# Residual step after w_mix_out: the first two column blocks of the new residual rows are transposed through DMA planes, with a new schedule of deferred steps

A Trainium2 kernel in Tile, reviewed for correctness before it was run.

## The reference

~~~python
import jax, jax.numpy as jnp
from jax import lax
import numpy as np
D_MODEL = 2048
BATCH = 1
SEQ = 256
DEPTH = 1
N_MEM = 256
RET_HEADS = 8
RET_QK_DIM = 128
RET_V_DIM = 256
D_RET_QK = RET_HEADS * RET_QK_DIM
D_RET_V = RET_HEADS * RET_V_DIM
RET_CHUNK = 128
RNN_WIDTH = D_MODEL
RNN_BLOCKS = 16
RNN_BLOCK = RNN_WIDTH // RNN_BLOCKS
RNN_CONV = 4
RG_C = 8.0
XA_HEADS = 4
XA_HEAD_DIM = D_MODEL // XA_HEADS
D_FF = 5632
FFN_CONV = 3
ROPE_BASE = 10000.0
NORM_EPS = 1e-6
GN_EPS = 1e-5
MAX_POS_OFFSET = 1024
kernel_name = "hybrid_retention_rglru_gated_merge"
def rmsnorm(x, w):
    xf = x.astype(jnp.float32)
    y = xf * lax.rsqrt(jnp.mean(xf * xf, axis=-1, keepdims=True) + NORM_EPS)
    return (y * w.astype(jnp.float32)).astype(x.dtype)
def rotary(x, positions):
    d = x.shape[-1]
    half = d // 2
    inv_freq = ROPE_BASE ** (-jnp.arange(0, half, dtype=jnp.float32) * 2.0 / d)
    ang = positions.astype(jnp.float32)[..., None] * inv_freq
    cos = jnp.cos(ang)[:, :, None, :].astype(x.dtype)
    sin = jnp.sin(ang)[:, :, None, :].astype(x.dtype)
    x1, x2 = x[..., :half], x[..., half:]
    return jnp.concatenate([x1 * cos - x2 * sin, x2 * cos + x1 * sin], axis=-1)
def causal_dwconv(x, w, bias):
    k, c = w.shape
    y = lax.conv_general_dilated(
        x, w[:, None, :].astype(x.dtype), window_strides=(1,), padding=((k - 1, 0),),
        dimension_numbers=("NWC", "WIO", "NWC"), feature_group_count=c)
    return y + bias.astype(x.dtype)
def chunkwise_retention(q, k, v):
    dtype = v.dtype
    q = q.astype(jnp.float32)
    k = k.astype(jnp.float32)
    v = v.astype(jnp.float32)
    b, s, h, dk = q.shape
    dv = v.shape[-1]
    n = RET_CHUNK
    c = s // n
    log_gamma = jnp.log1p(-(2.0 ** (-5.0 - jnp.arange(h, dtype=jnp.float32))))
    idx = jnp.arange(n, dtype=jnp.float32)
    rel = idx[:, None] - idx[None, :]
    causal = rel >= 0
    d_intra = jnp.where(causal[None], jnp.exp(log_gamma[:, None, None] * jnp.where(causal, rel, 0.0)[None]), 0.0)
    q_decay = jnp.exp(log_gamma[None, :] * (idx[:, None] + 1.0))
    k_decay = jnp.exp(log_gamma[None, :] * (n - 1.0 - idx[:, None]))
    chunk_decay = jnp.exp(log_gamma * n)
    qc = q.reshape(b, c, n, h, dk)
    kc = k.reshape(b, c, n, h, dk)
    vc = v.reshape(b, c, n, h, dv)
    scores = jnp.einsum("bcnhd,bcmhd->bchnm", qc, kc) * d_intra
    inner = jnp.einsum("bchnm,bcmhe->bcnhe", scores, vc)
    kv = jnp.einsum("bcmhd,bcmhe->bchde", kc * k_decay[None, None, :, :, None], vc)
    def step(state, kv_c):
        return state * chunk_decay[None, :, None, None] + kv_c, state
    init = jnp.zeros((b, h, dk, dv), jnp.float32)
    _, prev = lax.scan(step, init, jnp.moveaxis(kv, 1, 0))
    prev = jnp.moveaxis(prev, 0, 1)
    cross = jnp.einsum("bcnhd,bchde->bcnhe", qc * q_decay[None, None, :, :, None], prev)
    return (inner + cross).reshape(b, s, h, dv).astype(dtype)
def head_groupnorm(x, w):
    xf = x.astype(jnp.float32)
    mu = jnp.mean(xf, axis=-1, keepdims=True)
    xc = xf - mu
    var = jnp.mean(xc * xc, axis=-1, keepdims=True)
    y = xc * lax.rsqrt(var + GN_EPS) * w.astype(jnp.float32).reshape(x.shape[2], x.shape[3])
    return y.astype(x.dtype)
def rg_lru(xr, w_a, b_a, w_x, b_x, lam):
    b, s, w = xr.shape
    xb = xr.reshape(b, s, RNN_BLOCKS, RNN_BLOCK)
    gate_r = jax.nn.sigmoid(jnp.einsum("bsgi,gij->bsgj", xb, w_a).reshape(b, s, w) + b_a)
    gate_i = jax.nn.sigmoid(jnp.einsum("bsgi,gij->bsgj", xb, w_x).reshape(b, s, w) + b_x)
    log_a = -RG_C * gate_r.astype(jnp.float32) * jax.nn.softplus(-lam.astype(jnp.float32))
    a = jnp.exp(log_a)
    u = jnp.sqrt(-jnp.expm1(2.0 * log_a)) * (gate_i * xr).astype(jnp.float32)
    def combine(left, right):
        a_l, b_l = left
        a_r, b_r = right
        return a_l * a_r, a_r * b_l + b_r
    _, hseq = lax.associative_scan(combine, (a, u), axis=1)
    return hseq.astype(xr.dtype)
def memory_cross_attention(hn, mem_n, w_q, w_k, w_v, w_o):
    b, s, _ = hn.shape
    m = mem_n.shape[1]
    q = (hn @ w_q).reshape(b, s, XA_HEADS, XA_HEAD_DIM)
    k = (mem_n @ w_k).reshape(b, m, XA_HEADS, XA_HEAD_DIM)
    v = (mem_n @ w_v).reshape(b, m, XA_HEADS, XA_HEAD_DIM)
    logits = jnp.einsum("bshd,bmhd->bhsm", q, k).astype(jnp.float32) * (XA_HEAD_DIM ** -0.5)
    p = jax.nn.softmax(logits, axis=-1).astype(v.dtype)
    o = jnp.einsum("bhsm,bmhd->bshd", p, v).reshape(b, s, D_MODEL)
    return o @ w_o
def conv_gated_ffn(hn, w_up, conv_w, conv_b, w_down):
    up = causal_dwconv(hn @ w_up, conv_w, conv_b)
    gate, val = jnp.split(up, 2, axis=-1)
    return (jax.nn.silu(gate) * val) @ w_down
def setup_inputs(seed: int = 0) -> dict:
    key = jax.random.key(seed)
    ks = jax.random.split(key, 32)
    f32 = jnp.float32
    d_in = 2 * D_RET_QK + 2 * D_RET_V + 2 * RNN_WIDTH + 2 * D_MODEL
    def dense(k, shape, fan_in, scale=1.0):
        return jax.random.normal(k, shape, f32) * (scale * fan_in ** -0.5)
    def gain(k, shape):
        return 1.0 + 0.02 * jax.random.normal(k, shape, f32)
    def bias(k, shape):
        return 0.01 * jax.random.normal(k, shape, f32)
    u = jax.random.uniform(ks[10], (DEPTH, RNN_WIDTH), f32, 0.9, 0.999)
    start = jax.random.randint(ks[2], (BATCH, 1), 0, MAX_POS_OFFSET, dtype=jnp.int32)
    return {
        "x": jax.random.normal(ks[0], (BATCH, SEQ, D_MODEL), f32),
        "mem": jax.random.normal(ks[1], (BATCH, N_MEM, D_MODEL), f32),
        "positions": start + jnp.arange(SEQ, dtype=jnp.int32)[None, :],
        "norm_mix_w": gain(ks[3], (DEPTH, D_MODEL)),
        "w_in": dense(ks[4], (DEPTH, D_MODEL, d_in), D_MODEL),
        "ret_gn_w": gain(ks[5], (DEPTH, D_RET_V)),
        "rnn_conv_w": dense(ks[6], (DEPTH, RNN_CONV, RNN_WIDTH), RNN_CONV),
        "rnn_conv_b": bias(ks[7], (DEPTH, RNN_WIDTH)),
        "rg_w_a": dense(ks[8], (DEPTH, RNN_BLOCKS, RNN_BLOCK, RNN_BLOCK), RNN_BLOCK),
        "rg_b_a": bias(ks[9], (DEPTH, RNN_WIDTH)),
        "rg_w_x": dense(ks[11], (DEPTH, RNN_BLOCKS, RNN_BLOCK, RNN_BLOCK), RNN_BLOCK),
        "rg_b_x": bias(ks[12], (DEPTH, RNN_WIDTH)),
        "rg_lambda": jnp.log(u) - jnp.log1p(-u),
        "w_proj_ret": dense(ks[13], (DEPTH, D_RET_V, D_MODEL), D_RET_V),
        "w_proj_rnn": dense(ks[14], (DEPTH, RNN_WIDTH, D_MODEL), RNN_WIDTH),
        "w_mix_out": dense(ks[15], (DEPTH, D_MODEL, D_MODEL), D_MODEL, 0.5),
        "norm_xa_w": gain(ks[16], (DEPTH, D_MODEL)),
        "norm_mem_w": gain(ks[17], (DEPTH, D_MODEL)),
        "xa_w_q": dense(ks[18], (DEPTH, D_MODEL, D_MODEL), D_MODEL),
        "xa_w_k": dense(ks[19], (DEPTH, D_MODEL, D_MODEL), D_MODEL),
        "xa_w_v": dense(ks[20], (DEPTH, D_MODEL, D_MODEL), D_MODEL),
        "xa_w_o": dense(ks[21], (DEPTH, D_MODEL, D_MODEL), D_MODEL, 0.5),
        "norm_ffn_w": gain(ks[22], (DEPTH, D_MODEL)),
        "ffn_w_up": dense(ks[23], (DEPTH, D_MODEL, 2 * D_FF), D_MODEL),
        "ffn_conv_w": dense(ks[24], (DEPTH, FFN_CONV, 2 * D_FF), FFN_CONV),
        "ffn_conv_b": bias(ks[25], (DEPTH, 2 * D_FF)),
        "ffn_w_down": dense(ks[26], (DEPTH, D_FF, D_MODEL), D_FF, 0.5),
        "final_norm_w": gain(ks[27], (D_MODEL,)),
    }
def reference(x, mem, positions, norm_mix_w, w_in, ret_gn_w, rnn_conv_w, rnn_conv_b,
              rg_w_a, rg_b_a, rg_w_x, rg_b_x, rg_lambda, w_proj_ret, w_proj_rnn, w_mix_out,
              norm_xa_w, norm_mem_w, xa_w_q, xa_w_k, xa_w_v, xa_w_o,
              norm_ffn_w, ffn_w_up, ffn_conv_w, ffn_conv_b, ffn_w_down, final_norm_w):
    b, s, _ = x.shape
    sizes = [D_RET_QK, D_RET_QK, D_RET_V, D_RET_V, RNN_WIDTH, RNN_WIDTH, D_MODEL, D_MODEL]
    offsets = [int(o) for o in np.cumsum(sizes)[:-1]]
    h = x
    for l in range(DEPTH):
        hn = rmsnorm(h, norm_mix_w[l])
        q, k, v, g_ret, xr, yr, g_a, g_b = jnp.split(hn @ w_in[l], offsets, axis=-1)
        q = rotary(q.reshape(b, s, RET_HEADS, RET_QK_DIM), positions)
        k = rotary(k.reshape(b, s, RET_HEADS, RET_QK_DIM), positions) * (RET_QK_DIM ** -0.5)
        v = v.reshape(b, s, RET_HEADS, RET_V_DIM)
        ret = head_groupnorm(chunkwise_retention(q, k, v), ret_gn_w[l]).reshape(b, s, D_RET_V)
        ret_out = jax.nn.silu(g_ret) * ret
        xr = causal_dwconv(xr, rnn_conv_w[l], rnn_conv_b[l])
        hr = rg_lru(xr, rg_w_a[l], rg_b_a[l], rg_w_x[l], rg_b_x[l], rg_lambda[l])
        rnn_out = jax.nn.gelu(yr) * hr
        merged = (jax.nn.sigmoid(g_a) * (ret_out @ w_proj_ret[l])
                  + jax.nn.sigmoid(g_b) * (rnn_out @ w_proj_rnn[l]))
        h = h + merged @ w_mix_out[l]
        hn = rmsnorm(h, norm_xa_w[l])
        mem_n = rmsnorm(mem, norm_mem_w[l])
        h = h + memory_cross_attention(hn, mem_n, xa_w_q[l], xa_w_k[l], xa_w_v[l], xa_w_o[l])
        hn = rmsnorm(h, norm_ffn_w[l])
        h = h + conv_gated_ffn(hn, ffn_w_up[l], ffn_conv_w[l], ffn_conv_b[l], ffn_w_down[l])
    return rmsnorm(h, final_norm_w)
_drawn_inputs = setup_inputs
def setup_inputs(seed=0):
    import zlib
    import numpy as np
    out = dict(_drawn_inputs(seed))
    spreads = {}
    factors = {'norm_mix_w': 7.754,
     'ret_gn_w': 8.0,
     'rnn_conv_b': 8.0,
     'rg_b_a': 39.434,
     'rg_b_x': 29.796,
     'norm_xa_w': 8.0,
     'norm_mem_w': 8.0,
     'norm_ffn_w': 20.173,
     'ffn_conv_b': 40.672,
     'final_norm_w': 7.972}
    for name, (base, spread) in spreads.items():
        noise = np.random.default_rng([zlib.crc32(name.encode()), seed]).standard_normal(out[name].shape)
        drawn = base * np.exp(spread * noise) if base else spread * noise
        out[name] = __import__('jax').numpy.asarray(drawn.astype(out[name].dtype))
    for name, factor in factors.items():
        out[name] = (out[name] * factor).astype(out[name].dtype)
    return out
~~~

## The kernel before

This version passed the check below.

Parts that the change does not touch are left out, as marked.

~~~python
from contextlib import ExitStack
import numpy as np
import concourse.bass as bass
import concourse.tile as tile
from concourse import mybir
from concourse._compat import with_exitstack
F32 = mybir.dt.float32
F32R = mybir.dt.float32r
I32 = mybir.dt.int32
U16 = mybir.dt.uint16
AF = mybir.ActivationFunctionType
ALU = mybir.AluOpType
AX = mybir.AxisListType
P = 128
D = 2048
S = 256
NT = D // P
HEADS = 8
DK = 128
DV = 256
XH = 4
XD = D // XH
FF = 5632
NF = FF // P
BW = 512
KC = 4
KH = 2
RAW_BUFS = 6
PART_BUFS = 3
AHEAD = 2
WARM = 8
URGENT = 5
EPS = 1e-6
GN_EPS = 1e-5
FF_PARTS = [4, 4, 3]
O_Q, O_K, O_V, O_G = 0, 1024, 2048, 4096
O_XR, O_YR, O_GA, O_GB = 6144, 8192, 10240, 12288
C_ID, C_INVF, C_SIGN, C_DEC = 0, 128, 129, 130
C_WIDTH = 130 + HEADS * S
# ... lines 40 to 84 left out
def residual_plan(w):
    return [(w, 0, NT) + tuple(b * BW for b in bs) for bs in RESIDUAL[w]]
RESIDUAL = {"w_mix_out": ((0, 1), (2,), (3,)), "xa_w_v": ((0, 1), (2,), (3,)), "xa_w_o": ((0, 1), (2, 3))}
PAIR_UNITS = [
# ... lines 89 to 143 left out
):
    nc = tc.nc
    act, dve, pe, pool, sp = nc.scalar, nc.vector, nc.tensor, nc.gpsimd, nc.sync
    cp = ctx.enter_context(tc.tile_pool(name="cp", bufs=1))
    wp = ctx.enter_context(tc.tile_pool(name="wp", bufs=2))
    bp = ctx.enter_context(tc.tile_pool(name="bp", bufs=24))
    tp = ctx.enter_context(tc.tile_pool(name="tp", bufs=10))
    sp_ = ctx.enter_context(tc.tile_pool(name="sp", bufs=2))
    pm = ctx.enter_context(tc.tile_pool(name="pm", bufs=3, space=bass.MemoryType.PSUM))
    px = ctx.enter_context(tc.tile_pool(name="px", bufs=2, space=bass.MemoryType.PSUM))
    dp = ctx.enter_context(tc.tile_pool(name="dp", bufs=1, space=bass.MemoryType.DRAM))
# ... lines 155 to 158 left out
    def big(shape, dt=F32, s="b"):
        return bp.tile(shape, dt, tag="big", name=nm(s))
    def tmp(s="t"):
        return tp.tile([P, 2, S], F32, tag="tmp", name=nm(s))
    def acc():
        return pm.tile([P, 2, BW], F32, tag="acc", name=nm("acc"))
    def small(shape=(P, 2, S)):
        return px.tile(list(shape), F32, tag="sm", name=nm("sm"))
# ... lines 167 to 173 left out
    pa = cp.tile([P, P], F32, name="pa")
    pb = cp.tile([P, 80], F32, name="pb")
    pf = cp.tile([P, 4, NF2], F32, name="pf")
    act.dma_start(out=pa[:, 0:16], in_=by_feature[:, 0:16])
    cid = cp.tile([P, C_DEC], F32, name="cid")
# ... lines 179 to 181 left out
    ones = cp.tile([P, P], F32, name="ones")
    dve.memset(ones, 1.0)
    mhalf = cp.tile([P, 8], F32, name="mhalf")
    dve.memset(mhalf, -0.5)
    early = sp_.tile([P, 1], F32, tag="pt3", bufs=2, name="early")
    act.activation(early, ones[:, 0:1], AF.Identity, scale=ones[:, 1:2])
    warm = px.tile([P, 2, S], F32, tag="sm", name="warm")
# ... lines 189 to 203 left out
    def prefetch(n):
        while len(ahead) < n and taken[0] < len(stream):
# ... lines 206 to 209 left out
            if op == "new":
                raw = wp.tile([P, KC, BW], F32, tag="raw", bufs=RAW_BUFS, name=nm("raw"))
# ... lines 212 to 218 left out
            for a, b in pieces:
                if op == "new":
                    sp.dma_start(out=raw[:, a:b, :], in_=src[:, a:b, :])
                elif op == "add":
                    pool.dma_start(out=raw, in_=src, accum_op=ALU.add)
                if first and a == 0:
                    sp.dma_start(out=xs.rest[0], in_=xs.rest[1])
                elif first and a == 1 or a == 0 and taken[0] <= 4:
                    xs.load(2 * taken[0])
            if taken[0] == 5:
# ... lines 229 to 233 left out
            hi = wp.tile([P, KC, BW], F32R, tag="hi", bufs=PART_BUFS, name=nm("hi"))
            lo = wp.tile([P, KC, BW], F32R, tag="lo", bufs=PART_BUFS, name=nm("lo"))
            for a, b in pieces:
                if taken[0] <= 4:
                    xs[2 * (taken[0] - 1) + (b - 1) // KH]
                if first and b <= KH:
                    dve.tensor_copy(hi[:, a:b], raw[:, a:b])
                else:
# ... lines 242 to 275 left out
    def gemm_t(w, row, st, nk, col):
# ... lines 277 to 279 left out
        for k0, parts in chunks(nk, w, row, col):
            last = k0 + KC >= nk
            tiles = [(kk, j) for j in range(2) for kk in range(KC)]
            if first and k0 == 0:
                runs = [[(t, pr, kk, j) for t in (0, 1)] for pr in range(2) for kk in range(KC) for j in range(2)]
            elif last:
# ... lines 286 to 289 left out
            for i, run in enumerate(runs):
                for t, pr, kk, j in run:
# ... lines 292 to 297 left out
                    pe.matmul(
                        a, part, sx, start=k == 0 and t == 0, stop=k == nk - 1 and t == 0, skip_group_check=True
                    )
                if i + 1 == len(runs) // 2 and not last:
                    st[(k0 + KC) // 2 + 1]
        return accs
    def upper_n(o, ops, parts, start):
        for kk, (h, l) in enumerate(ops):
            hi = parts[kk // KH][0][:, kk % KH, :]
            pe.matmul(o, h, hi, start=start and kk == 0, stop=False, skip_group_check=True)
            pe.matmul(o, l, hi, start=False, stop=False, skip_group_check=True)
    def lower_n(o, ops, parts, stop):
        for kk, (h, _) in enumerate(ops):
            lo = parts[kk // KH][1][:, kk % KH, :]
            pe.matmul(o, h, lo, start=False, stop=stop and kk == KC - 1, skip_group_check=True)
    def gemm_n(w, row, st, nk, col):
        a = acc()
# ... lines 315 to 359 left out
    def pair_add(w, row, st, ss, c0, c1, hs, late=False):
        def add(o, i, op=ALU.add):
            dve.tensor_tensor(out=o, in0=o, in1=i, op=op)
        def out(kind, x, z, yu, rw):
            h0, h1 = (hrow[i] for i in hs)
            if kind == "q1":
                if late:
                    c = tp.tile([P, BW], F32, tag="tmp", name=nm("x1"))
# ... lines 368 to 382 left out
    def pair_out(w, st, ss, c0, r=None):
        o0, o1 = (big([P, 2, BW], s="o") for _ in range(2))
        if r is not None:
            neg = sp_.tile([P, 2], F32, tag="neg", name=nm("neg"))
# ... lines 387 to 443 left out
    def product(o, l, r, start, stop, behind=False):
        for i, (a, b) in enumerate(((l[0], r[0]), (l[0], r[1]), (l[1], r[0]))):
            ins = pe.matmul(o, a, b, start=start and i == 0, stop=stop and i == 2, skip_group_check=True)
            if behind and i == 0:
                tc.keep_in_program_order(ins)
    def halves(t, j, cs=slice(0, S)):
# ... lines 450 to 499 left out
    half_rs0 = cp.tile([P, 2], F32, name="half_rs0")
# ... lines 501 to 515 left out
    def rsqrt_small(ap, n, scale, eps):
        v = sp_.tile([P, n], F32, tag="rv", bufs=4, name=nm("rv"))
        dve.tensor_scalar(out=v, in0=ap, scalar1=scale, scalar2=eps, op0=ALU.mult, op1=ALU.add)
        o = sp_.tile([P, n], F32, tag="ro", bufs=5, name=nm("ro"))
        pool.tensor_tensor(out=o, in0=v, in1=mhalf[:, 0:n], op=ALU.pow)
        return o
    class Pairs(list):
# ... lines 523 to 525 left out
        def load(self, n):
            while len(self.raw) < n:
                k2 = len(self.raw)
                t = tmp("xt")
                src = self.src[:, 2 * k2 : 2 * k2 + 2, :]
                if k2 == 0 and self is xs:
                    sp.dma_start(out=t[:, 0, :], in_=src[:, 0, :])
                    self.rest = (t[:, 1, :], src[:, 1, :])
# ... lines 534 to 536 left out
        def __getitem__(self, i):
            while len(self) <= i:
                k2 = len(self)
                self.load(min(NT // 2, k2 + 2))
                t = self.raw[k2]
                if self.summed and k2 < KC:
                    for j in range(2):
                        act.activation(t[:, j, :], t[:, j, :], AF.Identity, scale=self.wcol(2 * k2 + j))
# ... lines 545 to 553 left out
    def rms(rows, pin=False):
        ss = sp_.tile([P, 2, 4], F32, tag="ss0", name=nm("ss"))
        for c in range(4):
            for tt in range(2):
                junk = tp.tile([P, BW], F32, tag="tmp", name=nm("junk"))
# ... lines 559 to 561 left out
        var = sp_.tile([P, 2], F32, tag="var", name=nm("var"))
# ... lines 563 to 566 left out
    rsb = cp.tile([P, S], F32, name="rsb")
# ... lines 568 to 574 left out
    cos = cp.tile([P, S], F32, name="cos")
    sin = cp.tile([P, S], F32, name="sin")
    TWO_PI = 2.0 * np.pi
# ... lines 578 to 580 left out
    MAGIC = 12582912.0
# ... lines 582 to 614 left out
    class Kept(list):
        def __init__(self, name, scale=None, summed=True):
            self.rows = dp.tile([NT // 2, P, 2, S], F32, name=name)
# ... lines 618 to 621 left out
        def __getitem__(self, i):
            while len(self) <= i:
# ... lines 624 to 626 left out
                self.append(split_pair(t, self.scale))
                if self.summed and len(self) <= KC:
                    self.sums.append(sums(t, self.scale))
            return list.__getitem__(self, i)
# ... lines 631 to 654 left out
    class KeptRows(list):
        def __init__(self, name, wcol=None):
            self.rows = dp.tile([4, S, 2 * BW], U16, name=name)
# ... lines 658 to 666 left out
        def __getitem__(self, i):
            while len(self) <= i:
# ... lines 669 to 673 left out
                self.append(split_pair(t))
                if self.wcol is not None and len(self) <= KC:
                    self.sums.append(sums(t))
            return list.__getitem__(self, i)
# ... lines 678 to 685 left out
    def retain(g, qr, kr, vs, dec, gates):
        stats = sp_.tile([P, 8, 2], F32, tag="mv", name=nm("mv"))
        raws = []
        def scores(hh):
# ... lines 690 to 694 left out
            pr_ = tp.tile([P, 384], F32, tag="tmp", name=nm("pret"))
            dve.tensor_tensor(out=pr_[:, 0:S], in0=sc[:, 0:S], in1=dec[:, hh, :], op=ALU.mult)
            dve.tensor_tensor(out=pr_[:, S:384], in0=sc[:, S:384], in1=dec[:, hh, 0:P], op=ALU.mult)
            phi, plo = (tp.tile([P, 384], F32R, tag="tmp", name=nm("ps")) for _ in range(2))
# ... lines 699 to 701 left out
        def values(hh, phi, plo):
# ... lines 703 to 709 left out
            bn = sp_.tile([P, 2, 6], F32, tag="bn", name=nm("bn"))
# ... lines 711 to 735 left out
            later(hh if hh < 3 else 5, lambda hh=hh: scores(hh))
    xs_sums = []
    def sum_x(i):
        t = tmp("xt")
        sp.dma_start(out=t, in_=x_t[:, 2 * i : 2 * i + 2, :])
        for j in range(2):
            act.activation(t[:, j, :], t[:, j, :], AF.Identity, scale=p_mix(2 * i + j))
        xs_sums.append(sums(t))
    def head_gate(a, t):
        for tt in range(2):
            act.activation(t[:, tt, :], a[:, tt, :], AF.Tanh, scale=half_rs0[:, tt : tt + 1])
        dve.scalar_tensor_tensor(out=t, in0=t, scalar=1.0, in1=a, op0=ALU.add, op1=ALU.mult)
        return t
    for g in range(2):
        dec = big([P, 4, S], s="dec")
        vs, turned = [], []
        for b, o in enumerate((O_Q, O_K)):
            a = qjoin if g == b == 0 else [joined(t, "q") for t in gemm_t("w_in", 0, xs, NT, o + g * BW)]
            if b == 0:
                sp.dma_start(
                    out=dec,
                    in_=consts[:, C_DEC + g * 4 * S : C_DEC + (g + 1) * 4 * S].rearrange("p (h s) -> p h s", s=S),
                )
            if g > 0:
                turned.append(rotated(a))
                if b == 0:
                    vs += [split_rows(v, rs0) for v in pair_out("w_in", xs, xs_sums, O_V + 1024)]
            else:
                if b == 1:
                    turned.append(rotated(a))
                v = gemm_n("w_in", 0, xs, NT, O_V + b * BW)
                if b == 0:
                    turned.append(rotated(a))
                    for i in range(KC):
                        later(i, lambda i=i: sum_x(i))
                vs.append(split_rows(v, rs0))
        qr, kr = turned
        gates = [head_gate(a, big([P, 2, BW], s="gate")) for a in pair_out("w_in", xs, xs_sums, O_G + g * 1024)]
        retain(g, qr, kr, vs, dec, gates)
    lam = pb[:, 0:16]
    def sm16(s):
        return cp.tile([P, 16], F32, name=s)
    lt = tmp("lt")
    l_abs, l_z, l_s, l_s2, l_p = (lt[:, 0, 16 * i : 16 * i + 16] for i in range(5))
    dve.scalar_tensor_tensor(out=l_abs, in0=lam, scalar=-1.0, in1=lam, op0=ALU.mult, op1=ALU.max)
    act.activation(l_z, l_abs, AF.Exp, scale=-1.0)
    dve.tensor_scalar_add(l_s, l_z, 2.0)
    dve.reciprocal(l_s, l_s)
    dve.tensor_mul(l_s, l_s, l_z)
    dve.tensor_mul(l_s2, l_s, l_s)
    dve.memset(l_p, 2.0 / 17.0)
    for i in range(7, -1, -1):
        dve.tensor_mul(l_p, l_p, l_s2)
        dve.tensor_scalar_add(l_p, l_p, 2.0 / (2 * i + 1))
    dve.tensor_mul(l_p, l_p, l_s)
    dve.tensor_scalar(out=l_z, in0=lam, scalar1=-1.0, scalar2=0.0, op0=ALU.mult, op1=ALU.max)
    dve.tensor_add(l_p, l_p, l_z)
    half_c, neg_half_c, half_ba, half_bx = (sm16(f"h{i}") for i in range(4))
    dve.tensor_scalar_mul(half_c, l_p, 4.0)
    dve.tensor_scalar_mul(neg_half_c, l_p, -4.0)
    dve.tensor_scalar_mul(half_ba, pa[:, 96:112], 0.5)
    dve.tensor_scalar_mul(half_bx, pa[:, 112:128], 0.5)
    K0 = float(np.sqrt(2.0 / np.pi))
    rnn = Kept("rnn", 0.5, False)
    def recur(b, rgw, xr, gl):
        aa, tt_, ti = big([P, 4, S], s="aa"), big([P, 4, S], s="tt"), big([P, 4, S], s="ti")
        def gates(j):
            t = 4 * b + j
            c1 = slice(t, t + 1)
            gp = small()
            for i in range(2):
                pe.matmul(gp[:, i, :], rgw[:, i, j, :], xr[:, j, :], start=True, stop=True)
            tr = tp.tile([P, S], F32, tag="tr", bufs=2, name=nm("tr"))
            act.activation(tr, gp[:, 0, :], AF.Tanh, scale=0.5, bias=half_ba[:, c1])
            act.activation(ti[:, j, :], gp[:, 1, :], AF.Tanh, scale=0.5, bias=half_bx[:, c1])
            act.activation(aa[:, j, :], tr, AF.Exp, scale=neg_half_c[:, c1], bias=neg_half_c[:, c1])
            act.activation(tt_[:, j, :], tr, AF.Tanh, scale=half_c[:, c1], bias=half_c[:, c1])
        def weigh():
            for pr in range(2):
                cs = slice(2 * pr, 2 * pr + 2)
                a2 = tmp("a2")
                dve.tensor_tensor(out=a2, in0=aa[:, cs, :], in1=aa[:, cs, :], op=ALU.mult)
                dve.scalar_tensor_tensor(
                    out=tt_[:, cs, :], in0=a2, scalar=1.0, in1=tt_[:, cs, :], op0=ALU.add, op1=ALU.mult
                )
            act.activation(tt_, tt_, AF.Sqrt, scale=0.25)
        def drive():
            dve.scalar_tensor_tensor(out=ti, in0=ti, scalar=1.0, in1=xr, op0=ALU.add, op1=ALU.mult)
            dve.tensor_tensor(out=ti, in0=ti, in1=tt_, op=ALU.mult)
        def scan():
            for j in range(4):
                dve.tensor_tensor_scan(
                    out=xr[:, j, :], data0=aa[:, j, :], data1=ti[:, j, :], initial=0.0, op0=ALU.mult, op1=ALU.add
                )
            for pr in range(2):
                o = tmp("rn")
                cs = slice(2 * pr, 2 * pr + 2)
                dve.tensor_tensor(out=o, in0=xr[:, cs, :], in1=gl[:, cs, :], op=ALU.mult)
                rnn.store(o)
        for j in range(4):
            later(j // 2, lambda j=j: gates(j))
        for n, fn in zip((2, 3, 4) if b < 3 else (6, 11, 17), (weigh, drive, scan)):
            later(n, fn)
    def recurrent(b):
        rgw = big([P, 2, 4, P], s="rgw")
        for i, src in enumerate((rg_w_a, rg_w_x)):
            sp.dma_start(out=rgw[:, i], in_=src[0, 4 * b : 4 * b + 4].rearrange("g i j -> i g j"))
        xr = big([P, 4, S], s="xr")
        for pr, a in enumerate(gemm_t("w_in", 0, xs, NT, O_XR + b * BW)):
            z = scaled(a, "xz")
            for j in range(2):
                t = 4 * b + 2 * pr + j
                y = xr[:, 2 * pr + j, :]
                act.activation(y, z[:, j, :], AF.Identity, scale=p_cw(3, t), bias=p_cb(t))
                for s in range(1, 4):
                    dve.scalar_tensor_tensor(
                        out=y[:, s:S], in0=z[:, j, 0 : S - s], scalar=p_cw(3 - s, t), in1=y[:, s:S],
                        op0=ALU.mult, op1=ALU.add,
                    )
        gl = big([P, 4, S], s="gl")
        for pr, a in enumerate(gemm_t("w_in", 0, xs, NT, O_YR + b * BW)):
            y = scaled(a, "yz")
            y2, th = tmp("y2"), tmp("yt")
            act.activation(y2, y, AF.Square)
            dve.tensor_scalar(out=y2, in0=y2, scalar1=0.044715 * K0, scalar2=K0, op0=ALU.mult, op1=ALU.add)
            dve.tensor_tensor(out=y2, in0=y2, in1=y, op=ALU.mult)
            act.activation(th, y2, AF.Tanh)
            dve.scalar_tensor_tensor(
                out=gl[:, 2 * pr : 2 * pr + 2, :], in0=th, scalar=1.0, in1=y, op0=ALU.add, op1=ALU.mult
            )
        later(0, lambda: recur(b, rgw, xr, gl))
    merged, merged_sums = [], []
    def turn_merged(m, pr):
        for t in transposed(m[:, :, pr * S : (pr + 1) * S]):
            merged.append(split_pair(t, 0.5))
    def turn_merged_by_dma(m, n):
        d = turn_planes(row_planes(m))
        def join(pr):
            t = join_planes(d, pr)
            merged.append(split_pair(t, 0.5))
            if len(merged) <= KC:
                merged_sums.append(sums(t, 0.5))
        for pr in range(2):
            later(n + pr, lambda pr=pr: join(pr))
    for b in range(4):
        recurrent(b)
    sig = []
    def gate(t, a):
        for tt in range(2):
            act.activation(t[:, tt, :], a[:, tt, :], AF.Tanh, scale=half_rs0[:, tt : tt + 1])
        sig.append(t)
    def reload(kept, n, tiles):
        later(n, kept.load)
        for i, m in enumerate(tiles):
            later(m, lambda i=len(kept.planned) + i: kept[i])
        kept.planned += tiles
    ret.planned = ()
    for c, b in ((O_GA, 0), (O_GA, 2), (O_GB, 0)):
        if c == O_GB:
            reload(ret, 5, (8, 9))
        for t in pair_out("w_in", xs, xs_sums, c + b * BW):
            gate(t, t)
    for b in (2, 3):
        reload(ret, 0, (2, 3))
        if b == 3:
            later(2, ret.load)
        gate(big([P, 2, BW], s="sig"), gemm_n("w_in", 0, xs, NT, O_GB + b * BW))
    for n in (0, 3):
        later(n, lambda i=6 + n // 3: ret[i])
    def gated(t, z):
        dve.scalar_tensor_tensor(out=t, in0=t, scalar=1.0, in1=z, op0=ALU.add, op1=ALU.mult)
    for b in (0, 2):
        if b == 2:
            for i in range(KC):
                later(7 + i, lambda i=i: rnn[i])
        for i, z in enumerate(pair_out("w_proj_ret", ret, ret.sums, b * BW)):
            gated(sig[b + i], z)
    for b in range(4):
        m = sig[4 + b]
        gated(m, gemm_n("w_proj_rnn", 0, rnn, NT, b * BW))
        dve.tensor_add(m, m, sig[b])
        if b < 3:
            later(0, lambda m=m, n=2 if b < 2 else 1: turn_merged_by_dma(m, n))
        else:
            for pr in range(2):
                later(pr, lambda m=m, pr=pr: turn_merged(m, pr))
    hrow = [load_rows(x, c) for c in range(2)]
    ms = Pairs(mem_t, p_mem, True)
    def residual(w, st, ssum, out, osum, wcol, steps=None):
        ss = sp_.tile([P, 2, 4], F32, tag="ss0", name=nm("ss"))
        for bs in RESIDUAL[w]:
            if steps:
                steps(bs[0])
            if len(bs) > 1:
                pair_add(w, 0, st, ssum, bs[0] * BW, bs[1] * BW, bs)
            else:
                h = hrow[bs[0]]
                dve.tensor_add(h, h, gemm_n(w, 0, st, NT, bs[0] * BW))
            for i, b in enumerate(bs):
                squares(hrow[b], ss, b)
                if b < 2 and len(RESIDUAL[w]) == 2:
                    n, m = ((0, 3), (4, 7))[i]
                    later(n, lambda b=b, m=m - n: turn_by_dma(b, m, out, osum, wcol))
                else:
                    for pr in range(2):
                        later(i if bs[0] and len(bs) > 1 else 2 * i + pr, lambda b=b, pr=pr: turn(b, pr, out, osum, wcol))
        return ss
    def turn_by_dma(b, m, out, osum, wcol):
        d = turn_planes(row_planes(hrow[b]))
        def join(pr):
            t = join_planes(d, pr)
            i = 4 * b + 2 * pr
            if osum is not None and len(out) < KC:
                for j in range(2):
                    act.activation(t[:, j, :], t[:, j, :], AF.Identity, scale=wcol(i + j))
                out.append(split_pair(t))
                osum.append(sums(t))
            else:
                out.append(split_cols(t, lambda j: wcol(i + j)))
        for pr in range(2):
            later(m + pr, lambda pr=pr: join(pr))
    def turn(b, pr, out, osum, wcol):
        with tc.high_priority(URGENT):
            turn_rows(hrow[b][:, :, pr * S : (pr + 1) * S], 4 * b + 2 * pr, out, osum, wcol)
    def turn_rows(rows, i, out, osum, wcol):
        for t in transposed(rows):
            if osum is not None and len(out) < KC:
                c = tmp("tc")
                for j in range(2):
                    act.activation(c[:, j, :], t[:, j, :], AF.Identity, scale=wcol(i + j))
                out.append(split_pair(c))
                osum.append(sums(c))
            else:
                out.append(split_cols(t, lambda j: wcol(i + j)))
    def squares(y, ss, i):
        for tt in range(2):
            square(y[:, tt, :], ss[:, tt, i : i + 1])
    def square(y, o):
        junk = tp.tile([P, BW], F32, tag="tmp", name=nm("junk"))
        act.activation(junk[:, 0 : y.shape[1]], y, AF.Square, accum_out=o)
    def rstd_rows(ss):
        var = sp_.tile([P, 2], F32, tag="var", name=nm("var"))
        dve.tensor_reduce(out=var, in_=ss, axis=AX.X, op=ALU.add)
        return rsqrt_small(var, 2, 1.0 / D, EPS)
    rsms = []
    ssm = sp_.tile([P, 2, 4], F32, tag="ss0", name="ssm")
    def memory_rows(c):
        t = load_rows(mem, c)
        def sum_up():
            squares(t, ssm, c)
            if c == 3:
                rsms.append(rstd_rows(ssm))
        later(2, sum_up)
    def memory_steps(b):
        if b == 0:
            for c in range(4):
                later(5 + 4 * c, lambda c=c: memory_rows(c))
            for c in (2, 3):
                later(1 + 4 * (c - 2), lambda c=c: hrow.append(load_rows(x, c)))
    h1s, h1s_sums = [], []
    ss1 = residual("w_mix_out", merged, merged_sums, h1s, h1s_sums, p_xa, memory_steps)
    hkept = dp.tile([4, P, 2, BW], F32, name="hkept")
    for b in range(4):
        sp.dma_start(out=hkept[b], in_=hrow[b])
    lscale = sp_.tile([P, 2], F32, tag="ls", name="lscale")
    dve.tensor_scalar_mul(lscale, rstd_rows(ss1), float(XD**-0.5))
    pTs, done = [], [0]
    def softmax(q, k):
        lg = small()
        for tt in range(2):
            for i in range(4):
                product(
                    lg[:, tt, :], halves(q[i // 2], i % 2, slice(tt * P, (tt + 1) * P)),
                    halves(k[i // 2], i % 2), i == 0, i == 3, tt + i == 0,
                )
        mx, nb, sm, rsm = (sp_.tile([P, 2], F32, tag=f"sx{i}", name=nm("sx")) for i in range(4))
        dve.tensor_reduce(out=mx, in_=lg, axis=AX.X, op=ALU.max)
        dve.scalar_tensor_tensor(out=nb, in0=mx, scalar=-1.0, in1=lscale, op0=ALU.mult, op1=ALU.mult)
        pr_ = tmp("prob")
        for tt in range(2):
            c1 = slice(tt, tt + 1)
            act.activation(
                pr_[:, tt, :], lg[:, tt, :], AF.Exp, scale=lscale[:, c1], bias=nb[:, c1], accum_out=sm[:, c1]
            )
        dve.reciprocal(rsm, sm)
        for tt in range(2):
            dve.tensor_scalar_mul(pr_[:, tt, :], pr_[:, tt, :], rsm[:, tt : tt + 1])
        later(2, lambda: transpose_probs(pr_))
    def transpose_probs(pr_):
        t = small()
        for kt in range(2):
            for tt in range(2):
                ins = pe.transpose(t[:, kt, tt * P : (tt + 1) * P], pr_[:, tt, kt * P : (kt + 1) * P], ident)
                if kt + tt == 0:
                    tc.keep_in_program_order(ins)
        if done[0] == len(pTs):
            two = big([P, 2, BW], s="pT")
            pTs.extend(two[:, i, :].rearrange("p (k s) -> p k s", s=S) for i in range(2))
        pT = pTs[done[0]]
        done[0] += 1
        act.copy(pT, t)
    qs = KeptRows("qs")
    for b in (0, 2):
        for i in range(KC):
            if b == 0 and i < 2:
                later(5 + 4 * i, lambda i=i: ms[i])
            elif b == 2:
                later(2 * i, lambda i=i: ms[i])
                later(9 + i // 2, lambda i=i: ms[KC + i])
        for i, o in enumerate(pair_out("xa_w_q", h1s, h1s_sums, b * BW)):
            later(1 + 2 * i, lambda b=b + i, o=o: qs.store(b, row_planes(o)))
    def turn_key(b, o):
        d = turn_planes(row_planes(o))
        ks = []
        for pr in range(2):
            later(5 + pr, lambda pr=pr: ks.append(split_pair(join_planes(d, pr))))
        later(8, lambda: softmax([qs[2 * b], qs[2 * b + 1]], ks))
    for b, at in ((0, ((2, 7, 9), (6, 10, 12))), (2, ((3, 9, 10), (8, 12, 14)))):
        for i, (n, *joins) in enumerate(at):
            later(n, qs.load)
            for pr, m in enumerate(joins):
                later(m, lambda i=2 * b + 2 * i + pr: qs[i])
        for i, o in enumerate(pair_out("xa_w_k", ms, ms.sums, b * BW, rsms[0])):
            later(1 + 4 * i, lambda b=b + i, o=o: turn_key(b, o))
    osp, osp_sums = [], []
    def attend(b, v):
        phi, plo = (tp.tile([P, 2, S], F32R, tag="tmp", name=nm("ps")) for _ in range(2))
        act.copy(phi, pTs[b])
        dve.tensor_tensor(out=plo, in0=pTs[b], in1=phi.bitcast(F32), op=ALU.subtract)
        for pr in range(2):
            o = small()
            for j in range(2):
                cs = slice((2 * pr + j) * P, (2 * pr + j + 1) * P)
                for kt in range(2):
                    product(
                        o[:, j, :], [t[:, kt, cs] for t in v], (phi[:, kt, :], plo[:, kt, :]), kt == 0, kt == 1,
                        pr + j + kt == 0,
                    )
            oc = tmp("oc")
            act.copy(oc, o)
            osp.append(split_pair(oc))
            if len(osp_sums) < KC:
                osp_sums.append(sums(oc))
    for i, o in enumerate(pair_out("xa_w_v", ms, ms.sums, 0)):
        later(1 + 3 * i, lambda b=i, o=o: attend(b, split_rows(o, rsms[0])))
    hrow = [big([P, 2, BW], s="nat") for _ in range(4)]
    for i in range(4):
        sp.dma_start(out=hrow[i], in_=hkept[i])
    for b in (2, 3):
        v = split_rows(gemm_n("xa_w_v", 0, ms, NT, b * BW), rsms[0])
        later(0, lambda b=b, v=v: attend(b, v))
    h2s = []
    ss2 = residual("xa_w_o", osp, osp_sums, h2s, None, p_ffn)
    rs2 = rstd_rows(ss2)
    later(3, lambda: spread_tokens(rs2))
    def up(c0, b, at, then):
        if at is None:
            for pr, a in enumerate(gemm_t("ffn_w_up", 0, h2s, NT, c0 + b * BW)):
                then(pr, scaled(a, "uz"))
            return
        d = turn_planes(row_planes(gemm_n("ffn_w_up", 0, h2s, NT, c0 + b * BW)))
        def turned(pr):
            z = join_planes(d, pr)
            dve.tensor_tensor(out=z, in0=z, in1=rsb2, op=ALU.mult)
            then(pr, z)
        for pr in range(2):
            later(at[pr], lambda pr=pr: turned(pr))
    def conv(c0, b, pr, z, dst):
        for j in range(2):
            t = c0 // P + 4 * b + 2 * pr + j
            y = dst[:, 2 * pr + j, :]
            act.activation(y, z[:, j, :], AF.Identity, scale=pf[:, 2, t : t + 1], bias=pf[:, 3, t : t + 1])
            for s in range(1, 3):
                dve.scalar_tensor_tensor(
                    out=y[:, s:S], in0=z[:, j, 0 : S - s], scalar=pf[:, 2 - s, t : t + 1], in1=y[:, s:S],
                    op0=ALU.mult, op1=ALU.add,
                )
    def down(b0, hid, b, final):
        n = len(hid) * 2
        h = hrow[b]
        if not final or b < 3:
            a = gemm_n("ffn_w_down", b0 * BW, hid, n, b * BW)
            dve.tensor_add(h, h, a)
            if final:
                finish(b)
            return
        accs = [acc(), acc()]
        parts = [p for _, ps in chunks(n, "ffn_w_down", b0 * BW, b * BW) for p in ps]
        for tt in range(2):
            for c in range(2):
                cs = slice(c * S, (c + 1) * S)
                for k in range(n):
                    hi, lo = (t[:, k % KH, cs] for t in parts[k // KH])
                    h_, l_ = halves(hid[k // 2], k % 2, slice(tt * P, (tt + 1) * P))
                    product(accs[c][:, tt, 0:S], (h_, l_), (hi, lo), k == 0, k == n - 1)
                y = h[:, tt, cs]
                dve.tensor_add(y, y, accs[c][:, tt, 0:S])
                junk = tp.tile([P, S], F32, tag="tr", bufs=2, name=nm("junk"))
                dve.scalar_tensor_tensor(
                    out=junk, in0=y, scalar=1.0, in1=y, op0=ALU.mult, op1=ALU.mult,
                    accum_out=ss3[:, tt, b + c : b + c + 1],
                )
            part = sp_.tile([P, 1], F32, tag="pt3", bufs=2, name=nm("pt3"))
# ... lines 1139 to 1153 left out
    ss3 = sp_.tile([P, 2, 5], F32, tag="ss3", bufs=1, name="ss3")
# ... lines 1155 to 1159 left out
    fkept = dp.tile([2, 4, P, 2, BW], F32, name="fkept")
# ... lines 1161 to 1167 left out
    def hidden(gt, vl, pr, summed):
# ... lines 1169 to 1173 left out
        hid.append(split_pair(o, 0.5))
        if summed and len(hid_sums) < KC:
            hid_sums.append(sums(o, 0.5))
    gkept = dp.tile([len(FF_PARTS), P, 4, S], F32, name="gkept")
# ... lines 1178 to 1188 left out
    for part, nb_ in enumerate(FF_PARTS):
# ... lines 1190 to 1192 left out
        for b in range(b0, b0 + nb_):
            gt, vl = [], big([P, 4, S], s="fv")
            last = b + 1 == b0 + nb_
            def load_gate(part=part, gt=gt):
                gt.append(big([P, 4, S], s="fg"))
                sp.dma_start(out=gt[0], in_=gkept[part - 1])
            if b0 and b == b0:
                later(2, load_gate)
            else:
                gt.append(big([P, 4, S], s="fg"))
                up(0, b, (1, 2), lambda pr, z, b=b, gt=gt: conv(0, b, pr, z, gt[0]))
            if last and final:
                later(0, lambda part=part: get_rows(part % 2, range(4)))
            def finish_up(pr, z, b=b, gt=gt, vl=vl, paired=paired):
                conv(FF, b, pr, z, vl)
                hidden(gt[0], vl, pr, paired)
            up(FF, b, None if last and final else (1, 2), finish_up)
        if not final:
            next_gate(part, b0 + nb_)
# ... lines 1212 to 1231 left out
_INS = [
    "x", "mem", "positions", "rg_w_a", "rg_w_x", "final_norm_w",
]
_BY_FEATURE = [
# ... lines 1236 to 1238 left out
def kernel(**inputs):
# ... lines 1240 to 1251 left out
    for name, a in given.items():
        arrays[f"in_{name}"] = a
        args.append(
            nc.dram_tensor(f"in_{name}", a.shape, mybir.dt.from_np(a.dtype), kind="ExternalInput").ap()
        )
    args.append(nc.dram_tensor("out_0", (1, S, D), F32, kind="ExternalOutput").ap())
# ... lines 1258 to 1262 left out
~~~

## The change

The cross-attention residual already turns its first two row blocks into feature-major operands by DMA, which spares the tensor engine and PSUM the transposes. The change gives the `w_mix_out` residual the same path for blocks 0 and 1. That plan runs a pair and then two single `gemm_n` blocks, so its turn and join steps get a tighter timetable, `((0, 2), (1, 4))`, meant to overlap with the block products that follow the pair.

~~~diff
--- before.py
+++ after.py
@@ -932,10 +932,10 @@
                 h = hrow[bs[0]]
                 dve.tensor_add(h, h, gemm_n(w, 0, st, NT, bs[0] * BW))
             for i, b in enumerate(bs):
                 squares(hrow[b], ss, b)
-                if b < 2 and len(RESIDUAL[w]) == 2:
-                    n, m = ((0, 3), (4, 7))[i]
+                if b < 2:
+                    n, m = ((0, 3), (4, 7))[i] if len(RESIDUAL[w]) == 2 else ((0, 2), (1, 4))[i]
                     later(n, lambda b=b, m=m - n: turn_by_dma(b, m, out, osum, wcol))
                 else:
                     for pr in range(2):
                         later(i if bs[0] and len(bs) > 1 else 2 * i + pr, lambda b=b, pr=pr: turn(b, pr, out, osum, wcol))
~~~

## The check

The check is the build for the chip, then a run in the instruction-level simulator with its race detector on. The run must end, and the outputs must be finite and agree with the reference within bounds. The ways it can end:

A. it passes
B. a data race: two accesses to the same memory (SBUF, PSUM or DRAM) that nothing orders, a PSUM bank conflict among them
C. a semaphore race: a wait that different increments can meet, or an increment or clear that is not ordered with a wait and can change what the wait sees
D. deadlock or hang: instructions wait on each other for ever, whether the build finds the cycle, the simulator stops, or the run times out
E. NaN or inf turns up in an output or on the way
F. wrong values: finite, but they differ from the reference by more than the check allows
G. a read of memory that was never written or still holds another tile's data, or an access out of bounds
H. the build refuses the kernel: no space, an operand or instruction that the hardware rules do not allow, or a check of the builder such as low-precision accumulation
I. the chip stops the program with an error

## The review, before the run

**What is touched.** `residual` is called for `w_mix_out`, whose plan `((0, 1), (2,), (3,))` has length 3, and for `xa_w_o`, whose plan has length 2. The `xa_w_o` timetable stays `((0, 3), (4, 7))`, so only the first call changes. Its `out` is `h1s`, a plain list filled by `append` and later read by index against the rows of `xa_w_q`. The order of the appends is therefore part of the result.

**Order of the appends (least trusted place).** `turn_by_dma` does not append at once. It starts the DMAs and defers two `join(pr)` calls by `m + pr`.
- If nested delays count from the step that queues them, block 0 has n=0, m=2, so its joins fall at steps 2 and 3 after the pair.
- On the same count, block 1 has n=1 and a passed delay of 3, so its joins fall at steps 4 and 5.

The pair is followed by `gemm_n(w, 0, st, NT, ...)` for block 2. With `KC = 4` and `NT = 16` it has four chunks. The stepping code is not shown, but several schedules fit one step per chunk:
- the old turns sat at `2 * i + pr`, which is 0 to 3;
- `reload(ret, 0, (2, 3))` is used per `gemm_n`;
- `spread_tokens` sits at step 3.

On that count, block 2's product covers steps 0 to 3. Then `squares(hrow[2])` runs and block 2 queues `turn(2, 0)` and `turn(2, 1)` with delays 0 and 1, which are steps 4 and 5. With equal steps served in queue order, the appends become:
- steps 2 and 3: b0p0, b0p1
- step 4: b1p0, b2p0
- step 5: b1p1, b2p1
- later: b3p0, b3p1

On that count, positions 3 and 4 of `h1s` are swapped: b2p0 lands where b1p1 belongs. If nested delays start one step later, the mixing is worse.

Nothing else restores order. `i = 4 * b + 2 * pr` selects only the norm weight, not the list position. The `len(out) < KC` test counts appends, so `h1s_sums[3]` is also built from b2p0. The sums agree with the list, and both are wrong against the weights.

**Effect.** On that count, two pairs of 256 features each, 512 of 2048, meet the wrong rows of `xa_w_q`. The relative error in q is about sqrt(2 · 0.25) ≈ 0.7. The norm gains are scaled by 8, so the logits are wide and the softmax is sharp. The attention picks other memory rows, and everything stays finite.

**What would save it.** If `gemm_n` stepped at least six times, joins at 4 and 5 would finish before block 2's turns. `attend` at step 4 (`1 + 3 * i`) hints weakly at more steps. However, `attend` appends both pairs in one call and survives a spill into the next product, so it proves little.

**Checked, less worrying.**
- `xa_w_o`: the conditional expression keeps the same tuple, and the `else` branch for blocks 2 and 3 is unchanged.
- Late binding: `b=b, m=m - n` and `pr=pr` are bound as defaults.
- Scaling: the join scales `t` in place by `wcol` before `split_pair` and `sums`, which matches `turn_rows`.
- Row lifetime: `hrow[b]` for b<2 is final after `pair_add`, and `squares` and `row_planes` only read it. Tile orders these accesses and the plane DMAs, so a race is unlikely.
- PSUM: the change removes transposes and adds no bank use.
- Slots: `big` has 24. If operand pairs and first-half sums take one each, merged (8), hrow (4), h1s (6) and sums (4) make 22 near the end. One or two plane tiles and a memory row come close to the limit, so a slot deadlock has a small chance.
- Availability: all joins run before `xa_w_q` begins, so indices exist.
- Operand rules: the same helpers already run for `xa_w_o` and merged.

Chances: A 23%, B 2%, C 1%, D 7%, E 1%, F 62%, G 2%, H 2%, I 0%.

Forecast: F

## The result

The version gave wrong values.

~~~text
output 0 (1, 256, 2048): relative error 4.068e-01 (under 2e-2 is asked for); farthest at (0, 28, 1304): 6.396847248077393 for -11.044882774353027
~~~

## The repair

A later version passed the same check. Against the failing version:

~~~diff
--- before.py
+++ after.py
@@ -928,19 +928,19 @@
                 steps(bs[0])
             if len(bs) > 1:
                 pair_add(w, 0, st, ssum, bs[0] * BW, bs[1] * BW, bs)
             else:
                 h = hrow[bs[0]]
                 dve.tensor_add(h, h, gemm_n(w, 0, st, NT, bs[0] * BW))
             for i, b in enumerate(bs):
                 squares(hrow[b], ss, b)
                 if b < 2:
-                    n, m = ((0, 3), (4, 7))[i] if len(RESIDUAL[w]) == 2 else ((0, 2), (1, 4))[i]
+                    n, m = ((0, 3), (4, 7))[i] if len(RESIDUAL[w]) == 2 else ((0, 1), (1, 2))[i]
                     later(n, lambda b=b, m=m - n: turn_by_dma(b, m, out, osum, wcol))
                 else:
                     for pr in range(2):
                         later(i if bs[0] and len(bs) > 1 else 2 * i + pr, lambda b=b, pr=pr: turn(b, pr, out, osum, wcol))
         return ss
     def turn_by_dma(b, m, out, osum, wcol):
         d = turn_planes(row_planes(hrow[b]))
         def join(pr):
             t = join_planes(d, pr)
~~~

## Why

**The fault.** `h1s` is a plain list. `turn_by_dma` and `turn_rows` both fill it with `out.append(...)`, so a pair's place in the list is its place in the order of the appends. The product with `xa_w_q` reads the list by index against weight rows. The number `i = 4 * b + 2 * pr` chooses only the norm weight through `wcol`, so nothing puts a late pair back in its place.

The line at fault is the timetable for the plan of length 3, `((0, 2), (1, 4))[i]`, used with `later(n, lambda b=b, m=m - n: turn_by_dma(...))` and, inside, `later(m + pr, ...)`. Counting nested delays from the step that queues them:

- Block 0 starts at step 0 and joins at steps 2 and 3.
- Block 1 starts at step 1 with a delay of 3 and joins at steps 4 and 5.

After the pair, `RESIDUAL["w_mix_out"]` has `(2,)`, a single `gemm_n`. With `NT = 16` and `KC = 4` it has four chunks. If it serves one step per chunk, that is steps 0 to 3. Block 1's joins then spill into the product of block 3. Meanwhile block 2 has queued its turns with delays 0 and 1 (`2 * i + pr` with i = 0), the same two steps. On this count the appends become b0p0, b0p1, b1p0, b2p0, b1p1, b2p1, b3p0, b3p1.

On this count places 3 and 4 are exchanged, so 512 of the 2048 features meet the wrong rows of `xa_w_q`. `h1s_sums[3]` is built from the same wrong pair, because `len(out) < KC` counts appends. The queries are wrong but finite, which fits a relative error of 4.068e-01 with no race reported. This order is fixed while the Python code is traced. Tile orders accesses to tiles and cannot see that a list holds its tiles in the wrong order.

**The repair.** One expression changes, to `((0, 1), (1, 2))`. On the same count, block 0 now joins at steps 1 and 2, and block 1 at steps 2 and 3. On this count all four fall within four steps, before block 2's turns are queued. On this count the two blocks meet at step 2; b0p1 was queued at step 0 and b1p0 at step 1, so queue order keeps them right.

On this count, to bring all four joins within four steps and keep the two blocks in order, both tuples had to move. With `((0, 2), (1, 2))` the joins would fall at 2, 3 and 2, 3 and interleave the two blocks (not run).

The repair cures the order for this plan. It does not make the order safe by construction: the list is still filled by `append`, and a shorter product or longer delays could break it again. Storing each pair and its sum at its own index, with the `len(out) < KC` test taken from that index too, would remove the dependence on the order of the appends (not run). The tuple `((0, 3), (4, 7))` for `xa_w_o` and the rest of `residual` are the same in both versions.

**Not settled.** The bodies of `later` and of `gemm_n`'s stepping are not printed. The four steps, the meaning of a nested delay and the service of ties in queue order are inferred. If a nested delay counts from the following step, the failing version still mixes the blocks and the repaired one still comes out in order, so the exact exchange is open while the cause stays the same. The printed error does not show which pairs moved.

## On a chip

Wrong values would come out on a chip too, because the wrong pairing of operands and weight rows is built into the instruction stream; nothing shown suggests that it would raise an error. This rests on the code (`out.append` and the `later` timetable); no chip run is shown.

## The review in hindsight

The review was right. The deciding step was to treat the order of appends as part of the result ("The order of the appends is therefore part of the result") and then to lay the delays against the steps of one `gemm_n`: joins at 2, 3, 4, 5 against steps 0 to 3, with block 2's turns at 4 and 5. It also closed the escape that `i` might restore the order, by noting that it picks only the norm weight.

It names at least six steps in `gemm_n` as what would save the version, which is enough. The estimate of 0.7 for the error in q is not comparable with the measured error of the output and was not tested.

## What to carry to other kernels

When deferred steps append to a list that is later read by index, the timetable decides values and not only speed. After any change to the delays, write out the step of every append, including nested delays and ties, check that the appends keep the order in which the list is read, and compare the last one with the number of steps the following product serves. A timetable that works behind a long paired product need not fit behind a shorter single one. Neither Tile's ordering nor the race detector sees such a permutation; in this check it was the comparison with the reference that showed it.
